# A change to a kernel

A Trainium2 kernel in raw Bass. Each change is traced through the code before it is run; then its result is given, and at the end why.

## The inputs

From the reference program:

~~~python
D_MODEL = 1024
BATCH = 1
SEQ = 512
DEPTH = 2
DEC_BATCH = 8
DEC_SEQ = 1
PAST_LEN = 1024
PAGE_SIZE = 128
ROPE_THETA = 10000.0
LN_EPS = 1e-5
NEG_INF = -1e30
ALPHA = (2 * DEPTH) ** 0.25
BETA = (8 * DEPTH) ** -0.25
N_EVEN = (DEPTH + 1) // 2
N_ODD = DEPTH // 2
WINDOW = 128
SWA_HEADS = 8
SWA_KV_HEADS = 2
SWA_HEAD_DIM = 64
SWA_GROUP = SWA_HEADS // SWA_KV_HEADS
RET_HEADS = 8
RET_DK = 64
RET_DV = 64
RET_CHUNK = 128
SWA_Q_W = SWA_HEADS * SWA_HEAD_DIM
SWA_KV_W = SWA_KV_HEADS * SWA_HEAD_DIM
RET_QK_W = RET_HEADS * RET_DK
RET_V_W = RET_HEADS * RET_DV
EVEN_SPLITS = (SWA_Q_W, SWA_KV_W, SWA_KV_W, RET_QK_W, RET_QK_W, RET_V_W, RET_V_W)
EVEN_IN_W = SWA_Q_W + 2 * SWA_KV_W + 2 * RET_QK_W + 2 * RET_V_W
EVEN_OUT_W = SWA_Q_W + RET_V_W
MLA_HEADS = 8
MLA_Q_RANK = 256
MLA_KV_RANK = 128
MLA_NOPE = 64
MLA_ROPE = 32
MLA_V = 64
MLA_IN_W = MLA_Q_RANK + MLA_KV_RANK + MLA_ROPE
MLA_ROW_W = MLA_KV_RANK + MLA_ROPE
Q_BLOCK = 128
N_MEM = 256
MEM_HEADS = 4
MOE_TOP_K = 2
~~~

The reference program's inputs, by name, type and shape:

~~~text
x_prompt: float32 [1, 512, 1024]
x_sample: float32 [8, 1, 1024]
mem_prompt: float32 [1, 256, 1024]
cache_swa_k: float32 [1, 8, 128, 2, 64]
cache_swa_v: float32 [1, 8, 128, 2, 64]
state_ret: float32 [1, 8, 8, 64, 64]
cache_mla: float32 [1, 80, 128, 160]
page_table: int32 [8, 8]
cache_mem_k: float32 [2, 8, 256, 4, 64]
cache_mem_v: float32 [2, 8, 256, 4, 64]
w_in_even: float32 [1, 1024, 2816]
swa_sink: float32 [1, 8]
ret_gn_g: float32 [1, 512]
ret_gn_b: float32 [1, 512]
w_out_even: float32 [1, 1024, 1024]
w_in_odd: float32 [1, 1024, 416]
mla_q_norm: float32 [1, 256]
mla_kv_norm: float32 [1, 128]
w_uq: float32 [1, 256, 768]
w_uk: float32 [1, 128, 8, 64]
w_uv: float32 [1, 128, 8, 64]
w_out_odd: float32 [1, 512, 1024]
w_mem_q: float32 [2, 1024, 256]
w_mem_k: float32 [2, 1024, 256]
w_mem_v: float32 [2, 1024, 256]
w_mem_o: float32 [2, 256, 1024]
moe_w_group: float32 [2, 1024, 4]
moe_b_group: float32 [2, 4]
moe_w_router: float32 [2, 1024, 16]
moe_b_router: float32 [2, 16]
moe_w_in: float32 [2, 16, 1024, 512]
moe_w_out: float32 [2, 16, 256, 1024]
ln_g: float32 [2, 3, 1024]
ln_b: float32 [2, 3, 1024]
~~~

## The kernel

This version passes the check below. Parts that the changes do not touch are left out, as marked.

~~~python
from contextlib import ExitStack
import numpy as np
import concourse.bass as bass
from concourse import mybir
F32 = mybir.dt.float32
I32 = mybir.dt.int32
U32 = mybir.dt.uint32
ALU = mybir.AluOpType
ACT = mybir.ActivationFunctionType
AX = mybir.AxisListType
P = 128
D = 1024
KD = D // P
SEQ = 512
DB = 8
T = SEQ + DB
HALF = T // 2
NT = 5
ROWS = [128, 128, 128, 128, 8]
PAST = 1024
DEPTH = 2
# ... lines 22 to 43 left out
LIMITS, TOKENS, FILLED, EPSILON, IOTA, OWN, SELECT, HEAD_CHUNK, SAMPLE_OF = 44, 52, 57, 58, 60, 192, 208, 228, 232
def tile_cols(t):
    return slice(t * P, t * P + ROWS[t])
def shape_constants():
# ... lines 48 to 92 left out
    for n in range(4):
        own = (4 * (n // 2) + row[:, None] == np.arange(8)[None, :]) & (head[:, None] % 2 == n % 2) & (head[:, None] < 8)
# ... lines 95 to 100 left out
    before = np.arange(NE)[None, :] < np.arange(NE)[:, None]
# ... lines 102 to 163 left out
def block_order():
    out = [("X", 0), ("X", 1), ("H", 0)]
    for b in range(BLOCKS_M):
        out += [("H", b + 1)] if b + 1 < BLOCKS_M else []
        out += [("T", b)]
        out += [("X", b + 2)] if b + 2 < BLOCKS_M else []
        out += [("Y", b)]
    return out
LATENT_IN = [("xT", 2, 0), ("xT", 2, 1), ("oin", 0), ("xT", 2, 2), ("oin", 1), ("xT", 2, 3), ("oinT", 0), ("oin", 2),
             ("xT", 2, 4), ("oinT", 1), ("oin", 3), ("oinT", 2), ("oin", 4), ("ukT",), ("oinT", 3), ("oinT", 4)]
LATENT_PE = [*LATENT_IN[:-2], ("qn", 0), ("oinT", 3), ("qn", 1), ("oinT", 4)]
# ... lines 175 to 186 stand in the diff
    jobs += SWA_SAMPLE
    for n in range(4):
        jobs += [("retS", n), ("retK", n)] + RET_WEAVE.get(("K", n), [])
        jobs += [("retO", n), ("retU", n)] + RET_WEAVE.get(("U", n), [])
        if n:
            jobs += [("retG", n - 1)]
    for l in range(DEPTH):
        if l == 1:
            jobs += LATENT_PE
# ... lines 196 to 213 left out
def decoder_step(nc, io, outs):
# ... lines 215 to 219 left out
    W = []
    def last_of(key):
        return max(((*key, t) for t in range(NT)), key=lambda k: J[k])
    def piece(name, src, shape, last):
        W.append((name, src, shape, last))
    def memory_pieces(l):
        for w in ("k", "v"):
            piece(("m" + w, l), io["w_mem_" + w][l].rearrange("(p k) n -> p k n", k=KD), (8, 256), ("mkv", l, 1))
# ... lines 228 to 237 stand in the diff
        if l == 0:
            for i in range(4):
                piece(("out", l, i), io["w_out_even"][0, 256 * i:256 * i + 256].rearrange("(k p) n -> p k n", p=P),
                      (2, 1024), last_of(("y", 0)))
        else:
            piece(("uk",), io["w_uk"][0].rearrange("c h n -> c (h n)"), (512,), ("ukT",))
            for i in range(2):
                piece(("oin", i), io["w_in_odd"][0].rearrange("(p k) n -> p k n", k=KD)[:, 4 * i:4 * i + 4, :],
# ... lines 246 to 256 left out
        for e in range(NE):
            first, last = first_block(e), last_block(e)
# ... lines 259 to 270 left out
    for n, (name, src, shape, last) in enumerate(W):
# ... lines 272 to 276 left out
        before = held.setdefault(slot, [])
# ... lines 278 to 281 left out
    with ExitStack() as ctx:
        def sb(name, shape, dt=F32):
# ... lines 284 to 292 left out
        cosf = sb("cosf", [P, T])
        sinf = sb("sinf", [P, T])
# ... lines 295 to 304 left out
        lnb = sb("lnb", [P, 2, D])
# ... lines 306 to 312 left out
        rowmax = sb("rowmax", [P, 2, 4])
# ... lines 314 to 338 left out
        qaT = part(4, T)
        kaD = part(2, T)
# ... lines 341 to 345 left out
        swapb = part(2, T)
# ... lines 347 to 407 left out
        ybuf = part(2, D)
        held_rows = part(2, T, at0=at[0])
# ... lines 410 to 449 left out
        ctx_row = part(2, P, at0=1288)
        qr_rep = part(8, P, at0=768)
# ... lines 452 to 461 stand in the diff
        pair_full = [sem(f"pair_full{i}") for i in range(4)]
        pair_free = [sem(f"pair_free{i}") for i in range(4)]
# ... lines 464 to 473 left out
        def pair(key):
            return PS[:, J[key] % 4, :]
# ... lines 476 to 478 left out
        def free(ins, key):
            ins.then_inc(pair_free[J[key] % 4], 1)
# ... lines 481 to 486 stand in the diff
            c = 512 * (k // SHARE) + (k % SHARE) * r
            return slice(c, c + r)
        def wview(name):
            n = WI[name]
            shape, slot = W[n][2], PLACE[n][0]
            size = int(np.prod(shape))
# ... lines 493 to 535 left out
        def _(sp):
            def load(dst, src, signal):
                sp.dma_start(dst, src).then_inc(s[signal], 16)
            load(ident[:, :], io["c_ident"], "ident_in")
            for t in range(NT):
                src = io["x_prompt"][0, t * P:t * P + P] if t < 4 else io["x_sample"].rearrange("b s d -> (b s) d")
                sp.dma_start(x[0:ROWS[t], t, :], src).then_inc(x_in[t], 16)
            def released(n):
                last = W[n][3]
                if last[0] == "moeH half":
                    sp.wait_ge(s["half_hidden"], BLOCKS_M * last[1] + last[2] + 1)
                else:
                    full(sp, last)
            def load_piece(n):
                name, src, shape, last = W[n]
# ... lines 551 to 555 left out
                elif slot >= SLOTS:
                    for t in (3, 4):
                        full(sp, ("y", 3 * name[1], t))
                    if name[1] == 0 and slot >= under_early_ln:
                        for t in range(NT):
                            wait_normed(sp, 1, t)
                    sp.wait_ge(s["states_out"], 16 * 2 * (DB + 1))
                    sp.wait_ge(s["stores_out"], 1)
                sp.dma_start(wview(name), src).then_inc(slot_landed[slot], 16)
            def spilled_weights(l, n):
                sem_ = spill_s[l]
                with spilled(sp, l):
                    for slot in range(3):
                        released(max(m for m in range(n) if PLACE[m][0] == slot))
                    for j in range(SPILL):
                        if j:
                            sp.wait_ge(sem_["pe"], PER_SPILL[l][0] * j)
# ... lines 573 to 579 left out
                    sp.wait_ge(sem_["pe"], PER_SPILL[l][0] * SPILL)
                    if l == 0:
                        sp.wait_ge(sem_["y_out"], 16 * SPILL)
            def expert_rows(l):
                for i in range(2):
                    sp.wait_ge(y_out[i], 16 * BLOCKS_M // 2 * (l + 1))
                for t in range(NT):
                    for c in range(2):
                        first = c * T + t * P
                        sp.dma_start(y_of[t][0:ROWS[t], c, :], y_tok[l][first:first + ROWS[t], :]).then_inc(y_in[t][c], 16)
            def memory_cache(l):
                if l:
                    full(sp, ("uv", 3))
                    sp.wait_ge(s["rows_out"], 16 * NT)
                else:
                    full(sp, ("sO",))
                    sp.wait_ge(s["stores_out"], 1)
# ... lines 597 to 604 left out
                if l == 0:
                    sp.wait_ge(s["gated_ready"], 5)
# ... lines 607 to 609 left out
            for n in range(len(W)):
# ... lines 611 to 615 left out
                if n == pages_before:
                    sp.wait_ge(s["ptab_in"], 16)
                    sp.wait_ge(s["moe_done"], 1)
                    full(sp, ("oin", 4))
                    for b in range(SP_REQUESTS):
                        request_pages(sp, b, "pages_in")
                if W[n][0][0] == "mo":
                    memory_cache(W[n][0][1])
                load_piece(n)
# ... lines 625 to 638 stand in the diff
            def load(dst, src, signal):
                pool.dma_start(dst, src).then_inc(s[signal], 16)
            def store(dst, src):
                pool.dma_start(dst, src).then_inc(s["stored"], 16)
                n_stored[0] += 1
            def load_ln(i, into=lnb):
                load(into[:, 0, :], io["ln_g"][i // 3, i % 3].partition_broadcast(P), "ln_in")
                load(into[:, 1, :], io["ln_b"][i // 3, i % 3].partition_broadcast(P), "ln_in")
            n_rstd = [0]
            def power(v):
                n_rstd[0] += 1
                pool.wait_ge(s["var_ready"], n_rstd[0])
                pool.tensor_tensor(v, v, small[0:v.shape[0], 36:36 + v.shape[1]], ALU.pow).then_inc(s["rstd_ready"], 1)
            def gains(i, t):
                if t == 0:
                    pool.wait_ge(s["ln_in"], 32 * (i + 1))
                    if i % 3 == 1:
                        pool.wait_ge(s["x_out"], 16 * NT * (i // 3 + 1))
                        pool.tensor_scalar(lnb[:, :, :], lnb[:, :, :], ALPHA, None, ALU.mult).then_inc(s["pool_step"], 1)
# ... lines 658 to 661 left out
                pool.tensor_tensor(x[0:r, t, :], x[0:r, t, :], lnb[0:r, 0, :], ALU.mult).then_inc(s["pool_step"], 1)
                step[0] += 1
                pool.wait_ge(s["pool_step"], step[0])
                pool.tensor_tensor(x[0:r, t, :], x[0:r, t, :], lnb[0:r, 1, :], ALU.add).then_inc(s["x_ready"], 1)
# ... lines 666 to 670 left out
            def dispatch(l):
# ... lines 672 to 687 left out
                else:
                    pool.wait_ge(s["cleared"], 16 * 9)
                for b in range(BLOCKS_M):
# ... lines 691 to 695 left out
                    if b == NT:
                        pool.wait_ge(s["x_ready"], NT * (2 * l + 1))
# ... lines 698 to 707 left out
                def add_rows(t, c):
# ... lines 709 to 711 left out
                    pool.dma_start(x[0:ROWS[t], t, :], y_tok[1][first:first + ROWS[t], :], accum_op=ALU.add).then_inc(added[t], 16)
# ... lines 713 to 760 left out
            for src, dst in ((Kw, swa_k_s), (Vw, swa_v_s)):
                store(dst[0].rearrange("b s h d -> s b (h d)"), src[:, :, :])
            for first in range(0, 2 * T, P):
                n = min(P, 2 * T - first)
                load(y_tok[1][first:first + n, :], io["c_zeros"][0:n, :], "cleared")
            full(pool, ("swO",))
            for par in range(2):
# ... lines 768 to 774 stand in the diff
                    full(pool, ("retO", n - 1))
                pool.tensor_tensor(qd, qrT[:, :, tile_cols(n)], qdec[:, :, :], ALU.mult).then_inc(s["qd_ready"], 1)
                power(st[:, 16:24])
            power(st[:, 16:24])
            pool.wait_ge(s["qd_ready"], 3)
            load(route[:, :, :], io["c_route"], "route_in")
# ... lines 781 to 800 left out
            for l in range(DEPTH):
                if l == 1:
                    for t in range(NT):
                        pool.wait_ge(s["oin_ready"], t + 1)
                        dst = mla_p[0, 0, t * P:t * P + P] if t < 4 else mla_s[0].rearrange("b s r -> (b s) r")
                        pool.dma_start(dst, rows[0:ROWS[t], t, :]).then_inc(s["rows_out"], 16)
                    full(pool, ("oin", 4))
                    for b in range(SP_REQUESTS, DB):
# ... lines 809 to 814 stand in the diff
                dispatch(l)
                if l == 0:
                    for t in range(NT):
                        tile_power(t)
                        if t == 3:
                            power(rms[0:P, 0, 2:4])
                    for t in range(1, NT):
# ... lines 822 to 832 stand in the diff
            def open_(key):
                n = J[key]
# ... lines 835 to 848 left out
            def quarter(q):
                return {"tile_position": (0, 96)} if q == 3 else {}
# ... lines 851 to 857 left out
            def attention_steps(kind, score, apply):
# ... lines 859 to 864 left out
                def step_t(i):
# ... lines 866 to 868 left out
                    pe.wait_ge(s["probs_ready"], base + i + 1)
# ... lines 870 to 919 left out
            def chunk(key, name, lhs):
                open_(key)
                landed(pe, name)
                close(by_feature(key, lhs, xk, KD), key)
            def plain(name, j):
                w = wview(name)
                return lambda k: w[:, k, j * P:j * P + P]
            def tokens(key, name, tiles, cols):
                o = open_(key)
                landed(pe, name)
                w = wview(name)
                width = cols.stop - cols.start
                for n, t in enumerate(tiles):
                    for k in range(KD):
                        mm = pe.matmul(o[0:ROWS[t], n * width:n * width + width], xT[:, k, tile_cols(t)], w[:, k, cols],
                                       start=(k == 0), stop=(k == KD - 1))
                close(mm, key)
            def chunks(what, i, j):
                name = ("ein", i + j // 2)
# ... lines 939 to 947 stand in the diff
                elif key[0] == "vgs":
                    o = open_(key)
                    for k in range(KD):
                        for q in range(4):
                            mm = pe.matmul(o[32 * q:32 * q + 8, 0:256], xT[:, k, tile_cols(4)], wview(("ein", 7 + q))[:, k, :],
                                           start=(k == 0), stop=(k == KD - 1), **quarter(q))
                    close(mm, key)
                else:
                    name = ("ein", 7 + 2 * ("vr", "g").index(key[0]) + key[1])
# ... lines 957 to 963 stand in the diff
            close(mm, key)
            taken(pe, ("va",))
            def swa_score(i, o, blk):
# ... lines 967 to 969 left out
                for h in (0, 2, 1, 3):
                    b, c = 64 * (h % 2), (h0 + h) // 2
                    mm = pe.matmul(o[:, bank_pos(h), 0:w], qaT[b:b + 64, c, n * P:n * P + P],
# ... lines 973 to 1021 left out
            def window_outputs():
# ... lines 1023 to 1025 left out
                for kv in range(2):
                    for b in range(DB):
                        for h in range(2):
                            c0 = 8 * b + 4 * kv + h
                            mm = pe.matmul(o[64 * h:64 * h + 64, 16 * kv + b:16 * kv + b + 9:8],
                                           Vw[:, b, 64 * kv:64 * kv + 64], pTs_sw[:, c0:c0 + 3:2], start=True, stop=True)
                close(mm, key)
            steps = {"kwT": window_keys, "swS": window_scores, "swR": window_rows,
                     "swT": lambda: from_rows(("swT",), sRs, 64, 1), "swO": window_outputs}
            for key in SWA_SAMPLE:
                if key[0] in steps:
# ... lines 1037 to 1043 stand in the diff
                o = open_(key)
                r = ROWS[n]
                pe.wait_ge(s["gated_ready"], n + 1)
# ... lines 1047 to 1049 left out
            for n in range(4):
                cols = tile_cols(n)
# ... lines 1052 to 1098 left out
            def state_updates(j):
# ... lines 1100 to 1104 left out
                for h in range(2):
                    last = []
                    for i, o in pairs:
                        rows_ = slice(32 * i, 32 * i + 8)
# ... lines 1109 to 1264 left out
            def experts(l):
# ... lines 1266 to 1270 left out
                pe.wait_ge(s["route_in"], 16)
                pe.wait_ge(s["picks_ready"], l + 1)
# ... lines 1273 to 1280 left out
                pe.wait_ge(s["places_ready"], l + 1)
# ... lines 1282 to 1384 left out
            def held_blocks():
                pe.wait_ge(s["held_ready"], 2)
                for t in LAST_TILES:
                    key = ("cmb", t)
                    o = open_(key)
                    r = ROWS[t]
# ... lines 1391 to 1404 stand in the diff
                    key = ("oinT", t)
                    o = open_(key)
                    r = ROWS[t]
                    pe.wait_ge(s["oin_ready"], t + 1)
                    for c, src in enumerate((cqn[0:r, t % 2, 0:P], cqn[0:r, t % 2, P:2 * P], rows[0:r, t, 0:P], kr4[0:r, t % 2, :])):
# ... lines 1410 to 1573 left out
                for j in range(4):
                    key = ("uv", j)
                    open_(key)
                    for q in range(2):
                        h = 2 * j + q
                        mm = by_feature(key, lambda k: wview(("uv",))[:, 64 * h:64 * h + 64], lambda k: ctxT[:, h, :], 1,
                                        out_rows=slice(64 * q, 64 * q + 64))
                    close(mm, key)
            memory_stage(0)
            experts(0)
# ... lines 1584 to 1590 stand in the diff
                return ap.rearrange("p (a b) -> p a b", a=2)[:, :, 0:HALF]
            return ap.rearrange("p (a b) -> p a b", a=2)
        def score_view(kind, i):
# ... lines 1594 to 1609 left out
        def _(act):
            def copy(dst, src):
                return act.activation(dst, src, ACT.Copy)
# ... lines 1613 to 1619 left out
            def take_xT(i, tiles=range(NT)):
                for t in tiles:
                    r = ROWS[t]
                    if i >= 0:
                        key = ("xT", i, t)
                        full(act, key)
                        dst, src = lambda k: xT[:, k, tile_cols(t)], lambda k: pair(key)[:, chunk_cols(k, r)]
# ... lines 1627 to 1633 left out
            def row_squares(i, n, t):
                r = ROWS[t]
                act.wait_ge(s["sum_ready"], NT * (i // 3) + n + 1)
                unread = pbuf[0:r, n % 2, :] if i == 3 * DEPTH - 1 else y_of[t][0:r, 0, :]
                act.activation(unread, x[0:r, t, :], ACT.Square, bias=centre[0:r, n % 3:n % 3 + 1],
                               accum_out=squares[0:r, n % 3:n % 3 + 1]).then_inc(s["squares_ready"], 1)
            def take_memory(key):
# ... lines 1641 to 1643 left out
                elif key[0] == "mkv":
# ... lines 1645 to 1647 left out
                    free(copy(mv[:, l, m, :], pair(key)[:, 512:768]), key)
                else:
                    take(key, mkT[:, key[1], :, :], lambda o: o[:, 0:512].rearrange("p (c q) -> p c q", c=2))
            def swap(i):
                key = CHUNKS[i][0]
                full(act, key)
                if i >= 2:
                    act.wait_ge(s["rope_done"], i - 1)
                for q in range(4):
# ... lines 1657 to 1673 stand in the diff
                elif key[0] == "g":
                    full(act, key)
                    g, o = gate_views(*key)
                    act.activation(g, o, ACT.Exp, scale=-1.0).then_inc(s["g_exp"], 1)
                else:
                    full(act, key)
                    for i in range(2):
                        copy(v_tok[0:8, 4, P + 256 * i:P + 256 * i + 256], pair(key)[32 * i:32 * i + 8, 0:256])
# ... lines 1682 to 1692 left out
            def attention_steps(kind):
                base = A0[kind]
                blocks = BLOCKS[kind]
                def exps(i):
                    n = base + i
                    g = blocks[i][2]
                    act.wait_ge(s["negmax_ready"], n + 1)
                    if kind == "swa":
                        act.activation(sinke[:, n % 2, :], sinke[:, n % 2, :], ACT.Exp)
                    for h in range(g):
                        ins = act.activation(prob_view(kind, i)[:, h, :], score_view(kind, i)[:, h, :], ACT.Exp,
                                             bias=negmax[:, n % 2, h:h + 1], scale=SCALE[kind],
                                             accum_out=rowsum[:, n % 2, h:h + 1])
# ... lines 1706 to 1745 left out
            def row_exps(dst, count, w, scale, sink):
# ... lines 1747 to 1750 left out
                act.activation(dst[0:count, 0:w], dst[0:count, 0:w], ACT.Exp, bias=st[0:count, 26:27], scale=scale,
                               accum_out=st[0:count, 28:29]).then_inc(s["row_exp"], 1)
# ... lines 1753 to 1789 left out
            def state_queries():
                act.wait_ge(s["q_state_zero"], 1)
                for par in range(2):
                    rows_ = slice(64 * par, 64 * par + 64)
# ... lines 1794 to 1884 left out
            def latent_attention():
# ... lines 1886 to 1894 left out
                def latent_squares(t):
# ... lines 1896 to 1900 left out
                    if t == NT - 1:
                        for q, c in ((0, 0), (1, 3), (2, 1)):
                            ins = act.activation(scratch[0:r, P * q:P * q + P], pair(key)[32 * q:32 * q + r, 0:P], ACT.Square,
                                                 accum_out=rms[0:r, t % 2, c:c + 1])
# ... lines 1905 to 1907 left out
                    act.activation(scratch[0:r, 256:384], pair(key)[0:r, 256:384], ACT.Square,
                                   accum_out=rms[0:r, t % 2, 1:2]).then_inc(s["sq_done"], 1)
# ... lines 1910 to 1935 left out
                act.wait_ge(s["moe_done"], 1)
# ... lines 1937 to 1943 left out
                def page_exps(i):
# ... lines 1945 to 1949 left out
                    free(act.activation(v[:, 0:1024], pair(key), ACT.Exp, bias=st[:, 26:27], scale=SCALE["mla"],
                                        accum_out=st[:, 28:29]), key)
# ... lines 1952 to 1965 left out
            act.wait_ge(s["lnc_in"], 16 * 2)
# ... lines 1967 to 1971 left out
            def scaled(n):
                t = LAST_TILES[n]
                r = ROWS[t]
                act.wait_ge(s["centred_ready"], n + 1)
                act.wait_ge(s["inverse_ready"], n + 1)
                act.activation(x[0:r, t, :], centred_rows[n][0:r, :], ACT.Copy, scale=rstd[0:r, t, 0:1]).then_inc(s["scaled_ready"], 1)
            for n, t in enumerate(LAST_TILES):
                row_squares(3 * DEPTH - 1, n, t)
                r = ROWS[t]
# ... lines 1981 to 1987 stand in the diff
            steps = [0]
            def link(ins):
                ins.then_inc(s["vec_step"], 1)
# ... lines 1991 to 2000 stand in the diff
                dve.tensor_tensor(dst, dst, swapb[:, i % 2, :], ALU.add).then_inc(s["rope_done"], 1)
            def gate(what, i):
# ... lines 2003 to 2006 left out
                if (what, i) == ("g", 0):
                    free(dve.tensor_tensor(g, o, g, ALU.mult), ("g", 0))
                    taken(dve, ("g", 0))
                    return
                taken(dve, ("g", 1) if what == "g" else ("vgs",))
                link(dve.tensor_tensor(g, raw_gate(what, i), g, ALU.mult))
# ... lines 2013 to 2020 stand in the diff
                blocks = BLOCKS[kind]
                def maxima(i):
# ... lines 2023 to 2033 left out
                    if kind == "swa":
# ... lines 2035 to 2037 left out
                        dve.tensor_tensor(sinke[:, m, 0:g], sk, rowmax[:, m, 0:g], ALU.subtract).then_inc(s["negmax_ready"], 1)
                    else:
                        dve.tensor_scalar(negmax[:, m, 0:g], rowmax[:, m, 0:g], -SCALE[kind], None, ALU.mult
                                          ).then_inc(s["negmax_ready"], 1)
                def scale(i):
# ... lines 2043 to 2052 left out
                    ins.then_inc(s["probs_ready"], 1)
# ... lines 2054 to 2110 left out
            def variance(ins):
                ins.then_inc(s["var_ready"], 1)
# ... lines 2113 to 2153 left out
            def gated(n):
# ... lines 2155 to 2161 left out
                dve.wait_ge(s["rstd_ready"], variance(dve.tensor_scalar(var, var, 1.0 / 64, EPS, ALU.mult, ALU.add)))
# ... lines 2163 to 2179 left out
            def new_sample_state(j):
# ... lines 2181 to 2183 left out
                for q in (0, 64):
                    ins = dve.scalar_tensor_tensor(Ss[q:q + 64, :, j, :], Ss[q:q + 64, :, j, :], small[q:q + 64, 12 + j:13 + j],
# ... lines 2186 to 2192 left out
            def latent_rows(t):
# ... lines 2194 to 2204 left out
                dve.wait_ge(s["rstd_ready"], variance(dve.tensor_scalar(m[:, 3:4], m[:, 1:2], 1.0 / 128, EPS, ALU.mult, ALU.add)))
# ... lines 2206 to 2220 left out
            def residual(i, t):
                r = ROWS[t]
                xt = x[0:r, t, :]
                if i == 3:
                    dve.wait_ge(s["x_ready"], NT + t + 1)
# ... lines 2226 to 2229 left out
                if t == NT - 1:
                    for q in range(4):
                        xq = xt[:, 256 * q:256 * q + 256]
                        ins = dve.scalar_tensor_tensor(xq, xq, ALPHA, pair(key)[32 * q:32 * q + 8, 0:256], ALU.mult, ALU.add)
# ... lines 2234 to 2244 left out
            def normalise(t, n):
                r = ROWS[t]
                dve.wait_ge(s["rstd_ready"], n)
# ... lines 2248 to 2256 left out
            def memory_stage(l):
# ... lines 2258 to 2265 left out
                def gains(t):
                    xt = x[0:ROWS[t], t, :]
                    full(dve, ("xT", 3 * l, t))
                    dve.wait_ge(normed[t], 3 * l + 1)
                    dve.wait_ge(s["ln_in"], 32 * (3 * l + 1))
# ... lines 2271 to 2280 left out
            def first_add(i, t):
                r = ROWS[t]
                dve.wait_ge(s["x_ready"], NT * (2 * (i // 3)) + t + 1)
                dve.wait_ge(y_in[t][0], 16 * (i // 3 + 1))
                link(dve.tensor_tensor(x[0:r, t, :], x[0:r, t, :], y_of[t][0:r, 0, :], ALU.add))
            def mean_of(n, t, total):
                dve.tensor_scalar(centre[0:ROWS[t], n % 3:n % 3 + 1], total, -1.0 / D, None, ALU.mult).then_inc(s["sum_ready"], 1)
            def second_add(i, t):
                r = ROWS[t]
                total = sums[0:r, t % 3:t % 3 + 1]
# ... lines 2291 to 2293 left out
            def combine_latents(after):
                n_of = {}
                def spread(t):
                    r = ROWS[t]
                    dve.wait_ge(s["squares_ready"], t + 1)
                    n_of[t] = variance(dve.tensor_scalar(rstd[0:r, t, 0:1], squares[0:r, t % 3:t % 3 + 1], 1.0 / D, EPS, ALU.mult, ALU.add))
                def finished(t):
                    r = ROWS[t]
                    dve.wait_ge(s["rstd_ready"], n_of[t])
                    dve.tensor_scalar(x[0:r, t, :], x[0:r, t, :], centre[0:r, t % 3:t % 3 + 1], rstd[0:r, t, 0:1], ALU.add, ALU.mult
                                      ).then_inc(normed[t], 1)
                steps = {"a": lambda t: first_add(2, t), "b": lambda t: second_add(2, t), "s": spread, "n": finished,
# ... lines 2306 to 2308 left out
            def combine_last():
                def rooted(n, t):
                    r = ROWS[t]
                    scale = rstd[0:r, t, 0:1]
                    dve.wait_ge(s["root_ready"], n + 1)
# ... lines 2314 to 2323 stand in the diff
                    total = sums[0:r, n % 3:n % 3 + 1]
# ... lines 2325 to 2341 stand in the diff
                        dve.wait_ge(s["ln_in"], 32 * 6)
                    dve.scalar_tensor_tensor(centred_rows[n][0:r, :], xt, centre[0:r, n % 3:n % 3 + 1], lnb[0:r, 0, :], ALU.add, ALU.mult
# ... lines 2344 to 2353 stand in the diff
                link(dve.tensor_tensor(tmp, v, mb, ALU.is_equal))
                link(dve.tensor_tensor(tmp, tmp, io4, ALU.mult))
                link(dve.tensor_reduce(rs[:, 11, :], tmp, AX.X, ALU.min))
                link(dve.tensor_tensor(out, rs[:, 11, :].unsqueeze(2).to_broadcast([P, NT, 4]), io4, ALU.is_equal))
            def router(l):
# ... lines 2359 to 2384 left out
                dve.tensor_tensor(picked[:, NT - 1, :], picked[:, NT - 1, :], small[:, FILLED:FILLED + 1].to_broadcast([P, NE]), ALU.mult
                                  ).then_inc(s["picks_ready"], 1)
# ... lines 2387 to 2446 left out
                for c in range(2):
                    ins = dve.tensor_tensor(hot_block[:, NT * c:NT * c + NT, 0, :], hot4[:, c], numbers.unsqueeze(2).to_broadcast([P, NT, NB]),
# ... lines 2449 to 2454 left out
                dve.tensor_tensor(hot_place, flat(place).unsqueeze(2).to_broadcast([P, 2 * NT, P]),
                                  small[:, IOTA:IOTA + P].unsqueeze(1).to_broadcast([P, 2 * NT, P]), ALU.is_equal
                                  ).then_inc(s["places_ready"], 1)
# ... lines 2458 to 2470 left out
            def experts(l):
# ... lines 2472 to 2508 left out
                with spilled(dve, l):
# ... lines 2510 to 2515 left out
                    for j in range(SPILL):
# ... lines 2517 to 2524 left out
                        if l:
                            tokens_of(spill_hot, 2 + j, sem_["dve"])
                            steps_s[0] += 1
                            for t in range(NT):
                                dve.wait_ge(sem_["pe"], per * j + 5 + t)
                                xt = x[0:ROWS[t], t, :]
                                dve.tensor_tensor(xt, PS[0:ROWS[t], t % 4, :], xt, ALU.add).then_inc(sem_["dve"], 1)
                                steps_s[0] += 1
            def latent_attention():
# ... lines 2534 to 2565 left out
                def gains(i):
                    if i == GAIN_BLOCKS:
                        dve.wait_ge(s["ln_in"], 32 * 3)
                    if i >= GAIN_BLOCKS:
                        t, c = divmod(i - GAIN_BLOCKS, 2)
                        xt = x[0:ROWS[t], t, :]
                        ins = dve.tensor_tensor(xt, xt, lnb[0:ROWS[t], c, :], (ALU.mult, ALU.add)[c])
                        if c:
                            ins.then_inc(s["x_ready"], 1)
# ... lines 2575 to 2579 left out
                for i in range(2):
                    own = small[:, OWN + 8 * i:OWN + 8 * i + 8]
                    ins = dve.tensor_tensor(srow[i][:, 1024:1032], pair(key)[:, 512 * i:512 * i + 8], own, ALU.add)
# ... lines 2583 to 2610 left out
            dve.wait_ge(s["lnc_in"], 16 * 2)
# ... lines 2612 to 2626 left out
def kernel(**inputs):
# ... lines 2628 to 2632 left out
    arrays, io = {}, {}
# ... lines 2634 to 2641 left out
    ln_g, ln_b = (given[n].reshape(3 * DEPTH, 1, KD, P) for n in ("ln_g", "ln_b"))
# ... lines 2643 to 2647 left out
        io[name] = nc.dram_tensor(f"in_{name}_dram", a.shape, _mybir.dt.from_np(a.dtype), kind="ExternalInput").ap()
# ... lines 2649 to 2653 left out
~~~

## The check

Each version is built for the chip and then run in the instruction-level simulator with its race detector on. The run must end, and the outputs must be finite and agree with the reference within bounds. A version can fail by a data race, a semaphore race, a deadlock, NaN or inf, wrong values, a read of memory that it has not written, or a refusal by the build. The simulator fills memory that was never written with NaN and refuses most reads of bytes that still belong to an earlier tile.

## Change 1, to the kernel above

~~~diff
--- before.py
+++ after.py
@@ -175,12 +175,13 @@
 LATENT_GROUPS = [slice(0, P), slice(P, 2 * P), slice(2 * P, 3 * P), slice(3 * P, 416)]
 LATENT_ROWS = {2: [0], 3: [1], 4: [2, 3, 4]}
 LAST_TILES = [0, 4, 1, 2, 3]
+ADDED_LAST = 3
 LAST_ADDS = [(0, 0), (4, 0), (1, 0), (2, 0), (0, 1), (4, 1), (3, 0), (1, 1), (2, 1), (3, 1)]
 COMBINE_DVE = keys("""a.0 b.0 a.1 s.0 b.1 n.0 a.2 s.1 x.0 r.0 b.2 n.1 a.3 s.2 x.1 r.1 b.3 n.2 a.4 s.3 x.2 r.2 b.4 n.3 s.4 x.3 r.3 n.4 x.4 r.4""")
 def psum_jobs():
     jobs = []
     jobs += [("xT", -1, t) for t in range(NT)]
-    jobs += [("qa", j) for j in range(4)] + [("ka", 0), ("ka", 1), ("va",)]
+    jobs += [("qa", j) for j in range(4)] + [("ka",), ("va",)]
     jobs += [("kaTok",), ("qr", 0)]
     for step, i in sliding_steps(len(SWA_BLOCKS)):
         jobs += SWA_WEAVE[i] if step == "W" else [("swa" + step, i)]
@@ -228,10 +229,6 @@
     ein_last = [("qa", 1), ("qa", 3), ("va",), ("qr", 1), ("qr", 3), ("kr", 1), ("kr", 3),
                 ("vgs",), ("vgs",), ("vgs",), ("vgs",)]
     for i, last in enumerate(ein_last):
-        if i == 2:
-            piece(("ka",), io["w_ka_twice"].rearrange("(p k) n -> p k n", k=KD), (8, 256), ("ka", 1))
-            piece(("va",), io["w_in_even"][0, :, 640:768].rearrange("(p k) n -> p k n", k=KD), (8, 128), last)
-            continue
         piece(("ein", i), io["w_in_even"][0, :, 256 * i:256 * i + 256].rearrange("(p k) n -> p k n", k=KD), (8, 256), last)
     memory_pieces(0)
     for l in range(DEPTH):
@@ -452,10 +449,10 @@
         pTp = pT[:, :, :].rearrange("p a (g r) -> p a g r", g=NPAGE)
         names = ["mem_loaded", "const_in", "ident_in", "router_in", "sink_in", "gn_in", "cache_in",
                  "state_in", "newk_in", "kc_in", "vc_in", "odd_in", "ptab_in", "pages_in", "late_pages_in", "ln_in", "stored",
-                 "var_ready", "rstd_ready", "x_ready", "last_ready", "swapped", "rope_done", "negmax_ready", "probs_ready",
+                 "var_ready", "rstd_ready", "x_ready", "last_ready", "swapped", "rope_done", "keys_copied", "negmax_ready", "probs_ready",
                  "vec_step", "pool_step", "g_exp", "qd_ready", "vm_ready", "q_state_zero", "q_state_ready", "gated_ready",
                  "row_neg", "row_exp", "row_probs", "router_neg", "router_exp", "moe_exp",
-                 "moe_done", "picks_ready", "places_ready", "route_in", "rope_in", "sum_ready", "squares_ready", "lnc_in", "cleared", "held_ready", "root_ready", "centred_ready", "inverse_ready", "scaled_ready", "end_ready",
+                 "moe_done", "picks_ready", "places_ready", "route_in", "rope_in", "sum_ready", "squares_ready", "lnc_in", "cleared", "held_ready", "root_ready", "centred_ready", "inverse_ready", "scaled_ready", "bias_out", "x_added",
                  "wr_zero", "stores_out", "rows_out",
                  "x_out", "x_stored", "half_hidden", "q_wide_zero", "q_wide_ready", "states_out", "tokens_ready", "sq_done", "qrS_zero", "oin_ready", "qrtok_ready"]
         s = {n: sem(n) for n in names}
@@ -481,6 +478,8 @@
         def taken(eng, key):
             n = J[key]
             eng.wait_ge(pair_free[n % 4], n // 4 + 1)
+        def rows_to(t):
+            return y_prompt[0, t * P:t * P + P] if t < 4 else y_sample.rearrange("b s d -> (b s) d")
         def wait_normed(eng, i, t):
             eng.wait_ge(normed[t], i + 1)
         def chunk_cols(k, r):
@@ -625,14 +624,10 @@
                 if W[n][0] == ("uq",):
                     expert_rows(0)
             spilled_weights(1, len(W))
-            for n, t in enumerate(LAST_TILES):
-                if n < NT - 1:
-                    sp.wait_ge(s["last_ready"], n + 1)
-                else:
-                    sp.wait_ge(s["end_ready"], 1)
-                dst = y_prompt[0, t * P:t * P + P] if t < 4 else y_sample.rearrange("b s d -> (b s) d")
-                sp.dma_start(dst, x[0:ROWS[t], t, :]).then_inc(s["x_stored"], 16)
-            sp.wait_ge(s["x_stored"], 16 * NT)
+            for n, t in enumerate(LAST_TILES[ADDED_LAST:]):
+                sp.wait_ge(s["last_ready"], n + 1)
+                sp.dma_start(rows_to(t), x[0:ROWS[t], t, :]).then_inc(s["x_stored"], 16)
+            sp.wait_ge(s["x_stored"], 16 * (NT - ADDED_LAST))
         @block.gpsimd
         def _(pool):
             step = [0]
@@ -768,7 +763,7 @@
                 for b in range(DB):
                     load(Ss[par * 64:par * 64 + 64, b, :, :],
                          io["state_ret"][0, b].rearrange("(j t) k e -> t k j e", t=2)[par], "state_in")
-            pool.wait_ge(s["rope_done"], 14)
+            pool.wait_ge(s["rope_done"], 13)
             pool.wait_ge(s["const_in"], 16 * 5)
             for n in range(1, 4):
                 if n > 1:
@@ -809,6 +804,8 @@
                         request_pages(pool, b, "late_pages_in")
                     pool.wait_ge(s["x_ready"], NT * 2)
                     load_ln(3)
+                    for dst in (y_prompt[0, 0:2 * P], rows_to(4)):
+                        pool.dma_start(dst, io["ln_b"][1, 2].partition_broadcast(dst.shape[0])).then_inc(s["bias_out"], 16)
                     for key in MEM_DVE[1]:
                         if key[0] in ("st", "sm"):
                             steps[key[0]](*key[1:])
@@ -822,11 +819,11 @@
                         power(rms[0:ROWS[t], t % 2, 2:4])
                     pool.wait_ge(s["stored"], 16 * n_stored[0])
                     pool.nop().then_inc(s["moe_done"], 1)
-            pool.wait_ge(s["ln_in"], 32 * 6)
-            for n, t in enumerate(LAST_TILES[:-1]):
-                r = ROWS[t]
+            pool.wait_ge(s["bias_out"], 16 * 2)
+            for n, t in enumerate(LAST_TILES[:ADDED_LAST]):
                 pool.wait_ge(s["scaled_ready"], n + 1)
-                pool.tensor_tensor(x[0:r, t, :], x[0:r, t, :], lnb[0:r, 1, :], ALU.add).then_inc(s["last_ready"], 1)
+                pool.dma_start(rows_to(t), x[0:ROWS[t], t, :], accum_op=ALU.add).then_inc(s["x_added"], 16)
+            pool.wait_ge(s["x_added"], 16 * ADDED_LAST)
             pool.wait_ge(s["stored"], 16 * n_stored[0])
         @block.tensor
         def _(pe):
@@ -939,9 +936,8 @@
                 chunk((what, j), name, plain(name, j % 2))
             for j in range(4):
                 chunks("qa", 0, j)
-            for kv in range(2):
-                chunk(("ka", kv), ("ka",), plain(("ka",), kv))
-            tokens(("va",), ("va",), range(NT), slice(0, P))
+            chunk(("ka",), ("ein", 2), plain(("ein", 2), 0))
+            tokens(("va",), ("ein", 2), range(NT), slice(P, 2 * P))
             def project(key):
                 if key[0] in ("qr", "kr"):
                     chunks(key[0], 3 if key[0] == "qr" else 5, key[1])
@@ -957,7 +953,8 @@
                     tokens(key, name, range(4), slice(0, 256))
             key = ("kaTok",)
             o = open_(key)
-            pe.wait_ge(s["rope_done"], 6)
+            pe.wait_ge(s["rope_done"], 5)
+            pe.wait_ge(s["keys_copied"], 1)
             for kv in range(2):
                 pe.transpose(o[:, 64 * kv:64 * kv + 64], kaD[0:64, kv, 384:512], ident[0:64, 0:64])
                 mm = pe.transpose(o[0:8, 128 + 64 * kv:192 + 64 * kv], kaD[0:64, kv, 512:520], ident[0:64, 0:64])
@@ -1037,7 +1034,7 @@
                     steps[key[0]]()
                 else:
                     project(key)
-            pe.wait_ge(s["rope_done"], 14)
+            pe.wait_ge(s["rope_done"], 13)
             taken(pe, ("vr", 1))
             def ret_gated(n):
                 key = ("retG", n)
@@ -1391,14 +1388,9 @@
                     for i in range(2):
                         b = SCATTERED[1] + i
                         taken(pe, ("moeY", 1, b))
-                        if t < NT - 1:
-                            for h in range(2):
-                                mm = pe.matmul(o[0:r, 512 * h:512 * h + 512], held_rows[:, i, tile_cols(t)],
-                                               ybuf[:, b % 2, 512 * h:512 * h + 512], start=(i == 0), stop=(i == 1))
-                        else:
-                            for q in range(4):
-                                mm = pe.matmul(o[32 * q:32 * q + r, 0:256], held_rows[:, i, tile_cols(t)],
-                                               ybuf[:, b % 2, 256 * q:256 * q + 256], start=(i == 0), stop=(i == 1), **quarter(q))
+                        for h in range(2):
+                            mm = pe.matmul(o[0:r, 512 * h:512 * h + 512], held_rows[:, i, tile_cols(t)],
+                                           ybuf[:, b % 2, 512 * h:512 * h + 512], start=(i == 0), stop=(i == 1))
                     close(mm, key)
             def latent_attention():
                 def oin_back(t):
@@ -1584,7 +1576,7 @@
             latent_attention()
             memory_stage(1)
             experts(1)
-        CHUNKS = [(("qa", j), qaT[:, j, :]) for j in range(4)] + [(("ka", j), kaD[:, j, :]) for j in range(2)]
+        CHUNKS = [(("qa", j), qaT[:, j, :]) for j in range(4)] + [(("ka",), None)]
         CHUNKS += [(("qr", j), qrT[:, j, :]) for j in range(4)] + [(("kr", j), krT[:, j, :]) for j in range(4)]
         def halves(ap):
             if ap.shape[1] == 1024:
@@ -1657,17 +1649,21 @@
                     a, b = 32 * q, 32 * (q ^ 1)
                     ins = copy(halves(swapb[a:a + 32, i % 2, :]), halves(pair(key)[b:b + 32, :]))
                 ins.then_inc(s["swapped"], 1)
-            for i in range(6):
+            for i in range(5):
                 swap(i)
+            act.wait_ge(s["rope_done"], 5)
+            for kv in range(2):
+                ins = copy(kaD[64 - 64 * kv:128 - 64 * kv, kv, :], kaD[64 * kv:64 * kv + 64, kv, :])
+            ins.then_inc(s["keys_copied"], 1)
             key = ("va",)
             full(act, key)
             copy(v_tok[:, 0:4, 0:P], pair(key)[:, 0:512].rearrange("p (t n) -> p t n", t=4))
             free(copy(v_tok[0:8, 4, 0:P], pair(key)[0:8, 512:640]), key)
             def take_projected(key):
                 if key[0] == "qr":
-                    swap(6 + key[1])
+                    swap(5 + key[1])
                 elif key[0] == "kr":
-                    swap(10 + key[1])
+                    swap(9 + key[1])
                 elif key[0] == "vr":
                     i = key[1]
                     take(key, v_tok[:, 0:4, P + 256 * i:P + 256 * i + 256], lambda o: o.rearrange("p (t n) -> p t n", t=4))
@@ -1981,7 +1977,7 @@
                 act.wait_ge(s["squares_ready"], NT + n + 1)
                 act.activation(rstd[0:r, t, 0:1], squares[0:r, n % 3:n % 3 + 1], ACT.Sqrt, scale=1.0 / D,
                                bias=small[0:r, EPSILON:EPSILON + 1]).then_inc(s["root_ready"], 1)
-                if n:
+                if n and n <= ADDED_LAST:
                     scaled(n - 1)
         @block.vector
         def _(dve):
@@ -1991,10 +1987,22 @@
                 steps[0] += 1
                 dve.wait_ge(s["vec_step"], steps[0])
             dve.wait_ge(s["rope_in"], 16 * 2)
+            def rotate_keys(i, key):
+                own = [(slice(64 * kv, 64 * kv + 64), kaD[64 * kv:64 * kv + 64, kv, :]) for kv in range(2)]
+                for rows_, dst in own:
+                    ins = dve.tensor_tensor(halves(dst), halves(pair(key)[rows_, :]), halves(cosf[rows_, :]), ALU.mult)
+                free(ins, key)
+                link(dve.tensor_tensor(swapb[:, i % 2, :], swapb[:, i % 2, :], sinf[:, :], ALU.mult))
+                for rows_, dst in own:
+                    ins = dve.tensor_tensor(dst, dst, swapb[rows_, i % 2, :], ALU.add)
+                ins.then_inc(s["rope_done"], 1)
             def rotate_chunk(i):
                 key, dst = CHUNKS[i]
                 full(dve, key)
                 dve.wait_ge(s["swapped"], i + 1)
+                if dst is None:
+                    rotate_keys(i, key)
+                    return
                 d = halves(dst)
                 free(dve.tensor_tensor(d, halves(pair(key)), halves(cosf[:, :]), ALU.mult), key)
                 link(dve.tensor_tensor(swapb[:, i % 2, :], swapb[:, i % 2, :], sinf[:, :], ALU.mult))
@@ -2013,8 +2021,8 @@
             def between(n):
                 for key in SWA_WEAVE[n]:
                     if key[0] in ("qr", "kr"):
-                        rotate_chunk((6 if key[0] == "qr" else 10) + key[1])
-            for i in range(7):
+                        rotate_chunk((5 if key[0] == "qr" else 9) + key[1])
+            for i in range(6):
                 rotate_chunk(i)
             def attention_steps(kind):
                 base = A0[kind]
@@ -2314,10 +2322,10 @@
                     dve.reciprocal(scale, scale).then_inc(s["inverse_ready"], 1)
                 def finished(n, t):
                     r = ROWS[t]
-                    dve.wait_ge(s["inverse_ready"], NT)
-                    dve.wait_ge(s["centred_ready"], NT)
+                    dve.wait_ge(s["inverse_ready"], n + 1)
+                    dve.wait_ge(s["centred_ready"], n + 1)
                     dve.scalar_tensor_tensor(x[0:r, t, :], centred_rows[n][0:r, :], rstd[0:r, t, 0:1], lnb[0:r, 1, :], ALU.mult, ALU.add
-                                             ).then_inc(s["end_ready"], 1)
+                                             ).then_inc(s["last_ready"], 1)
                 def summed(n, t):
                     r = ROWS[t]
                     xt = x[0:r, t, :]
@@ -2325,17 +2333,8 @@
                     key = ("cmb", t)
                     dve.wait_ge(added[t], 32)
                     full(dve, key)
-                    if t < NT - 1:
-                        free(dve.scalar_tensor_tensor(xt, pair(key)[0:r, :], 1.0, xt, ALU.mult, ALU.add, accum_out=total), key)
-                        taken(dve, key)
-                    else:
-                        for q in range(4):
-                            xq = xt[:, 256 * q:256 * q + 256]
-                            ins = dve.scalar_tensor_tensor(xq, pair(key)[32 * q:32 * q + r, 0:256], 1.0, xq, ALU.mult, ALU.add,
-                                                           accum_out=rowmax[0:r, 0, q:q + 1])
-                        free(ins, key)
-                        taken(dve, key)
-                        link(dve.tensor_reduce(total, rowmax[0:r, 0, :], AX.X, ALU.add))
+                    free(dve.scalar_tensor_tensor(xt, pair(key)[0:r, :], 1.0, xt, ALU.mult, ALU.add, accum_out=total), key)
+                    taken(dve, key)
                     mean_of(n, t, total)
                     dve.wait_ge(s["sum_ready"], NT + n + 1)
                     if n == 0:
@@ -2344,10 +2343,11 @@
                                              ).then_inc(s["centred_ready"], 1)
                 for n, t in enumerate(LAST_TILES):
                     summed(n, t)
-                    if n:
+                    if n and n <= ADDED_LAST:
                         rooted(n - 1, LAST_TILES[n - 1])
-                rooted(NT - 1, LAST_TILES[-1])
-                finished(NT - 1, LAST_TILES[-1])
+                    if n >= ADDED_LAST:
+                        rooted(n, t)
+                        finished(n, t)
             def first_max(out, m, v, tmp):
                 mb = m.unsqueeze(2).to_broadcast([P, NT, 4])
                 io4 = small[:, 32:36].unsqueeze(1).to_broadcast([P, NT, 4])
~~~

### Trace

1. The diff, hunk by hunk.
 - `ADDED_LAST = 3`; `("ka", 0), ("ka", 1)` become one PSUM job `("ka",)`, so every later `J` drops by one.
 - Pieces: the special `ka`/`va` pieces go; `("ein", 2)` now covers columns 512 to 768 and is released by `("va",)`.
 - Semaphores: `keys_copied`, `bias_out`, `x_added` added, `end_ready` removed; helper `rows_to`.
 - SP: stores only `LAST_TILES[3:]`, waiting on `last_ready`.
 - Pool: `rope_done` 13; two bias DMAs into the outputs; three accumulating DMAs replace the final adds.
 - PE: key chunk and `va` from `("ein", 2)`; `kaTok` waits; `rope_done` 13; `held_blocks` loses its quarter layout.
 - ACT: swap numbering, two copies inside `kaD`, `scaled` limited to three.
 - DVE: `rotate_keys`, renumbered chunks, new tail in `combine_last`.

2. Weight columns. `SWA_Q_W` is 512 and `SWA_KV_W` is 128, so keys are columns 512–639 and values 640–767. Piece 2 starts at 256*2 = 512. `plain(("ein", 2), 0)` takes 0:128 and `tokens(..., slice(P, 2 * P))` takes 128:256. Both match, and the release key `("va",)` is the later user on PE. `qa` uses pieces 0 and 1. Slot placement code is left out, but `wview` looks pieces up by name.

3. PSUM jobs. xT take 0–4, qa 5–8, ka 9, va 10, kaTok 11, qr0 12. Could kaTok wedge? Its bank pair 3 was last used by job 7 (`qa`, 2), which DVE frees in chunk 2. qr0 needs job 8, freed in chunk 3. Neither needs anything PE issues after kaTok.

4. Rope trips. `CHUNKS` has 4 + 1 + 8 = 13 entries, ka at index 4, qr at 5–8, kr at 9–12. `range(6)` on DVE covers 0–5, the same set through qr0. On ACT `range(5)` ends with ka, and `swap(5 + key[1])`, `swap(9 + key[1])` agree with `between`. The totals 13 match both printed end waits. For `swap(5)`, `rope_done` at least 4 means chunks 0–3 are done, so `swapb[:, 1]`, last used by chunk 3, is free. Any `rope_done` count in a left-out line cannot be checked.

5. `rotate_keys`. For kv = 0 the destination is `kaD[0:64, 0, :]`, for kv = 1 `kaD[64:128, 1, :]`; `halves` of a 64-row PSUM slice, of `cosf[rows_, :]` and of the destination all give [64, 2, 260]. Inputs share a start partition, 0 or 64, so no SBUF pair straddles quadrants. Is the add reading unfinished products? The `link` on the `swapb` multiply comes after both products on the same engine and is waited for; the Trainium skill describes VectorE as strict FIFO, and the next add is behind that completion wait. Bank release rides on the second product, and ACT's reads of the same pair ended before `swapped` reached 5. Closed.

6. The copied halves. ACT waits `rope_done` 5, then copies `kaD[0:64, 0]` to rows 64–127 and `kaD[64:128, 1]` to rows 0–63. PE transposes `kaD[0:64, kv, ...]`, so kv = 1 needs ACT's copy: `pe.wait_ge(s["keys_copied"], 1)` supplies it, with the increment on the second copy. `swa_score` reads both row halves later on PE, after that wait. Do ACT and PE block each other? DVE chunk 4 needs `swapped` 5, which ACT raised before waiting, and the ka matmuls, issued before kaTok. No cycle. ACT reaches `full(act, ("va",))` afterwards, and va was issued before kaTok.

7. `held_blocks` for t = 4: `o[0:8, 512 * h:...]` writes 8 rows in two banks, each with its own `start` at i = 0 and `stop` at i = 1, 512 fp32 columns each, one bank. DVE reads `pair(key)[0:8, :]` with one accumulator `total`. The removed `rowmax` reduction leaves with its only reader; `free` and `taken` remain.

8. The last norm, by hand over n. DVE: summed 0; summed 1, rooted 0; summed 2, rooted 1; summed 3, rooted 2, rooted 3, finished 3; summed 4, rooted 4, finished 4. ACT: root 0; root 1, scaled 0; root 2, scaled 1; root 3, scaled 2; root 4. Does `rooted(3)` on DVE wait for something behind `scaled(2)`? ACT issues root 3 before `scaled(2)`, and `scaled(2)` needs `inverse_ready` 3 from `rooted(2)`, which needs only root 2. Root 4 needs `sum_ready` NT + 5 from summed 4, after finished 3, which needs `inverse_ready` 4 and `centred_ready` 4, both already raised on DVE. No deadlock.

9. Ring of three. Summed 3 rewrites `centre` column 0. ACT's `row_squares(0)` read it; DVE passed `rooted(1)`, hence `root_ready` 2, hence ACT's root 0 completed. Summed 4 rewrites column 1 after `rooted(3)`. `x` tile 2 is rewritten by `finished(3)` after root 4 was counted, so ACT's square of it has ended. `lnb[:, 1]` is read after DVE's own `ln_in` 192 wait at n = 0, so Pool's dropped wait is not missed.

10. Output DMAs. `LAST_TILES[:3]` is 0, 4, 1: prompt rows 0–255 and the sample rows, exactly the two bias destinations. SP stores tiles 2 and 3, rows 256–511, disjoint. `last_ready` is 1 after finished 3 and 2 after finished 4, matching n + 1; `x_stored` ends at 32.
 Is the accumulate ordered behind the bias? The Trainium skill says nothing else holds the bytes and the earlier DMA's full semaphore must be awaited; `pool.wait_ge(s["bias_out"], 16 * 2)` is the full sum of both. Accumulate is issued from Pool, the engine that skill requires, fp32 to fp32. The three adds have distinct rows, and only their total 48 is awaited. Source `x` is complete through `scaled_ready` n + 1. The bias loop sits inside `if l == 1`, so it runs once. The value is gain × normalised row plus `ln_b[1, 2]`, the same sum as before.
 A 256-row broadcast lies wholly in DRAM, so 128 partitions do not bind; a builder limit on `partition_broadcast` is not visible.

11. Names: `end_ready` has no printed user left. Two more semaphores net; the total cannot be formed from the printed lines.

12. Weighing: no printed line produces a fault. The riskiest new access is the accumulating DMA onto outputs, closed by the `bias_out` 32 wait; next is the shifted key copy, closed by `keys_copied`. Residual doubt lies in left-out counts, weight slots and the broadcast of 256. The version is expected to pass.

Verdict before the run: it passes the check (chance of passing: 83 in 100).

### Result

The version passed the check. It also gave the right result on a Trainium2 chip.

## Why change 1 passed

A near version failed with a semaphore race:

~~~text
SemaphoreRace: SP (I-1805) increments semaphore 159:x_stored from 48 to 64 and is not ordered after Pool (I-13390)'s wait for it >= 48, which can be met by Pool (I-2902) (incremented it to 16), Pool (I-2904) (incremented it to 32), Pool (I-2906) (incremented it to 48) and also by Pool (I-2904) (incremented it to 32), Pool (I-2906) (incremented it to 48) and this update: on hardware the wait may pass after either.
~~~

From that version to this one:

~~~diff
--- before.py
+++ after.py
@@ -453,5 +453,5 @@
                  "vec_step", "pool_step", "g_exp", "qd_ready", "vm_ready", "q_state_zero", "q_state_ready", "gated_ready",
                  "row_neg", "row_exp", "row_probs", "router_neg", "router_exp", "moe_exp",
-                 "moe_done", "picks_ready", "places_ready", "route_in", "rope_in", "sum_ready", "squares_ready", "lnc_in", "cleared", "held_ready", "root_ready", "centred_ready", "inverse_ready", "scaled_ready", "bias_out",
+                 "moe_done", "picks_ready", "places_ready", "route_in", "rope_in", "sum_ready", "squares_ready", "lnc_in", "cleared", "held_ready", "root_ready", "centred_ready", "inverse_ready", "scaled_ready", "bias_out", "x_added",
                  "wr_zero", "stores_out", "rows_out",
                  "x_out", "x_stored", "half_hidden", "q_wide_zero", "q_wide_ready", "states_out", "tokens_ready", "sq_done", "qrS_zero", "oin_ready", "qrtok_ready"]
@@ -628,5 +628,5 @@
                 sp.wait_ge(s["last_ready"], n + 1)
                 sp.dma_start(rows_to(t), x[0:ROWS[t], t, :]).then_inc(s["x_stored"], 16)
-            sp.wait_ge(s["x_stored"], 16 * NT)
+            sp.wait_ge(s["x_stored"], 16 * (NT - ADDED_LAST))
         @block.gpsimd
         def _(pool):
@@ -823,5 +823,6 @@
             for n, t in enumerate(LAST_TILES[:ADDED_LAST]):
                 pool.wait_ge(s["scaled_ready"], n + 1)
-                pool.dma_start(rows_to(t), x[0:ROWS[t], t, :], accum_op=ALU.add).then_inc(s["x_stored"], 16)
+                pool.dma_start(rows_to(t), x[0:ROWS[t], t, :], accum_op=ALU.add).then_inc(s["x_added"], 16)
+            pool.wait_ge(s["x_added"], 16 * ADDED_LAST)
             pool.wait_ge(s["stored"], 16 * n_stored[0])
         @block.tensor
~~~

The easiest place to break was the completion count of the output DMAs, now issued from two queues. SP stores tiles 2 and 3 and counts `x_stored`; Pool accumulates tiles 0, 4 and 1 and counts `x_added`. Each semaphore has one issuing queue, and each final wait asks for the full sum: `16 * (NT - ADDED_LAST)` = 32 on SP, `16 * ADDED_LAST` = 48 on Pool. No other set of increments can meet either wait.

In the near version Pool's three DMAs also incremented `x_stored`, and SP waited for `16 * NT` = 80. The message reports a wait for 48 on that semaphore (its I-13390 is labelled Pool) that Pool's I-2902, I-2904 and I-2906 can meet, or two of those together with SP's I-1805. So reaching 48 did not show which DMAs had landed. The rule comes from the message; the DMA skill page agrees in warning that two DMAs in flight on one semaphore can fill each other's count. The printed near version shows no wait for 48; that wait's source line is unknown.

The accumulate itself is kept right by `pool.wait_ge(s["bias_out"], 16 * 2)`, the full sum of both bias DMAs, before any accumulate reads those rows.

The trace in hindsight. The forecast was right. Step 10 decided it: it split the rows between the two queues and recounted `last_ready` 2, `x_stored` 32, `bias_out` 32 and `x_added` 48, all of which hold. It did not say that sharing one semaphore between the queues was the danger, though its separate totals close it. Step 5's question whether the add reads unfinished products closes on the `link` and the queue order. Step 9's "root 4" must be read as `root_ready` reaching 4, the root of n = 3: the root that step 8 calls root 4 comes after `finished(3)`. Steps 2, 4, 10 and 11 left slot placement, unseen `rope_done` counts, the 256-row `partition_broadcast` and the semaphore total open; the pass and the chip run settle that the build accepts them and that the result is right there.

To carry over. When a change moves some output DMAs from SP to a second issuing queue, Pool's as here, check that each queue's DMAs count on a semaphore of their own, and that each wait asks for its semaphore's full sum at that point.
